# A change to a kernel

A Trainium2 kernel in raw Bass. Each change is traced through the code before it is run; then its result is given, and at the end why.

## The inputs

From the reference program:

~~~python
D_MODEL = 1024
BATCH = 1
SEQ = 1024
DEPTH = 2
N_EVEN = (DEPTH + 1) // 2
N_ODD = DEPTH // 2
HEAD_DIM = 64
ATTN_HEADS = D_MODEL // (2 * HEAD_DIM)
ATTN_KV_HEADS = max(1, ATTN_HEADS // 4)
WINDOW = 128
ATTN_BLOCK = 128
SSM_D_INNER = D_MODEL // 2
SSM_HEAD_DIM = 64
SSM_HEADS = SSM_D_INNER // SSM_HEAD_DIM
SSM_GROUPS = 2
SSM_D_STATE = 128
SSM_CONV = 4
SSM_CHUNK = 128
SSM_CONV_CH = SSM_D_INNER + 2 * SSM_GROUPS * SSM_D_STATE
Q_COLS = ATTN_HEADS * HEAD_DIM
KV_COLS = ATTN_KV_HEADS * HEAD_DIM
MIX_WIDTH = Q_COLS + SSM_D_INNER
IN_COLS = Q_COLS + 2 * KV_COLS + SSM_D_INNER + SSM_CONV_CH + SSM_HEADS
CONV_CH = D_MODEL
CONV_KERNEL = 31
MOE_GROUPS = 4
MOE_EXPERTS_PER_GROUP = 8
MOE_EXPERTS = MOE_GROUPS * MOE_EXPERTS_PER_GROUP
MOE_TOP_K = 2
EXPERT_FF = D_MODEL // 2
MOE_BLOCK = 128
RMS_EPS = 1e-6
LN_EPS = 1e-5
kernel_name = 'hybrid_swa_ssd_conformer_hmoe'
~~~

The reference program's inputs, by name, type and shape:

~~~text
x: float32 [1, 1024, 1024]
mix_norm_g: float32 [1, 1024]
w_in: float32 [1, 1024, 2312]
q_norm_g: float32 [1, 64]
k_norm_g: float32 [1, 64]
attn_sinks: float32 [1, 8]
ssm_conv_w: float32 [1, 4, 1024]
ssm_conv_b: float32 [1, 1024]
ssm_dt_bias: float32 [1, 8]
ssm_a_log: float32 [1, 8]
ssm_d: float32 [1, 8]
ssm_out_norm_g: float32 [1, 512]
w_out: float32 [1, 1024, 1024]
conv_norm_g: float32 [1, 1024]
conv_w_pw1: float32 [1, 1024, 2048]
conv_b_pw1: float32 [1, 2048]
conv_w_dw: float32 [1, 31, 1024]
conv_b_dw: float32 [1, 1024]
conv_ln_g: float32 [1, 1024]
conv_ln_b: float32 [1, 1024]
conv_w_pw2: float32 [1, 1024, 1024]
conv_b_pw2: float32 [1, 1024]
moe_norm_g: float32 [2, 1024]
moe_w_group: float32 [2, 1024, 4]
moe_b_group: float32 [2, 4]
moe_w_expert: float32 [2, 1024, 32]
moe_b_expert: float32 [2, 4, 8]
moe_w_gate_up: float32 [2, 32, 1024, 1024]
moe_w_down: float32 [2, 32, 512, 1024]
~~~

## The kernel

This version passes the check below. Parts that the changes do not touch are left out, as marked.

~~~python
from contextlib import ExitStack
import numpy as np
import concourse.bass as bass
import concourse.mybir as mybir
from concourse.alu_op_type import AluOpType as ALU
F32 = mybir.dt.float32
I32 = mybir.dt.int32
BF16 = mybir.dt.bfloat16
ACT = mybir.ActivationFunctionType
AX = mybir.AxisListType
P = 128
D = 1024
T = 1024
NT = T // P
KD = D // P
DH = 64
NH = 8
NKV = 2
NS = 8
DI = 512
# ... lines 21 to 27 stand in the diff
NG, EG = 4, 8
NE = NG * EG
FF = 512
KF = FF // P
NR = NG + NE
NEG = -1.0e30
RMS_EPS = 1e-6
LN_EPS = 1e-5
MAX_OVER = NE
TB = 32
# ... lines 38 to 46 left out
    def __init__(self, eng, sem, per=None):
        self.eng, self.sem, self.per, self.base, self.n = eng, sem, per, 0, 0
# ... lines 49 to 51 left out
        self.base, self.n = turn * self.per, 0
# ... lines 53 to 56 left out
def at(i, n=1):
    return bass.ds(i, n)
# ... lines 59 to 61 left out
def semaphores(nc, ctx, suffix=""):
# ... lines 63 to 74 left out
    def make(name):
        made.append(ctx.enter_context(nc.semaphore(name + suffix)))
        return made[-1]
    return make
class Trunk:
    def __init__(self, nc, ins, out):
        self.nc, self.i, self.out = nc, ins, out
    def build(self):
        nc = self.nc
        with ExitStack() as ctx:
            self.ctx = ctx
            sb = lambda name, shape, dt=F32: ctx.enter_context(nc.sbuf_tensor(name, shape, dt))
            self.x = sb("x_res", [P, NT, D])
            self.ident = sb("ident", [P, P])
            self.upper = sb("upper", [P, P])
# ... lines 90 to 98 stand in the diff
            self.ybuf = nc.dram_tensor("y_rows", (2 * T, D), F32).ap()
# ... lines 100 to 136 stand in the diff
        kd = sb("kd", [P, NKV, 2, DH])
        qT = sb("qT", [P, 4, P])
        kT = sb("kT", [P, NKV, 2, P])
# ... lines 140 to 142 left out
        cb = sb("cb", [P, KC, SCONV - 1 + P])
        cv = sb("cv", [P, KC, P])
        sx = sb("sx", [P, KC, P])
# ... lines 146 to 157 left out
        acum = sb("acum", [P, NS])
# ... lines 159 to 162 left out
        cbm = sb("cbm", [P, 2, P])
        xdt = sb("xdt", [P, NS, DH])
        xde = sb("xde", [P, NS, DH])
        xskip = sb("xskip", [P, DI])
        btm = sb("btm", [P, 2 * P])
# ... lines 168 to 180 stand in the diff
        xb_turned, cb_done, scored, rows_done, probs_turned = sem("xb_turned"), sem("cb_done"), sem("scored"), sem("rows_done"), sem("probs_turned")
        pv_done, y_done, y_turned, o_done = sem("pv_done"), sem("y_done"), sem("y_turned"), sem("o_done")
        q_out, kv_out, z_out, x0_out, x1_out = sem("q_out"), sem("kv_out"), sem("z_out"), sem("x0_out"), sem("x1_out")
        qT_ready, xb_out, cb_out, s_out, rows_out, pT_ready = sem("qT_ready"), sem("xb_out"), sem("cb_out"), sem("s_out"), sem("rows_out"), sem("pT_ready")
        pv_out, y_out, yT_ready, x_added = sem("pv_out"), sem("y_out"), sem("yT_ready"), sem("x_added")
        qk_squared, qk_summed, qk_rstd, qk_normed = sem("qk_squared"), sem("qk_summed"), sem("qk_rstd"), sem("qk_normed")
# ... lines 187 to 190 left out
        y2_ready, y_squared, y_rstd, ycat_ready = sem("y2_ready"), sem("y_squared"), sem("y_rstd"), sem("ycat_ready")
        halo_ready, s_masked = sem("halo_ready"), sem("s_masked")
        v_ready, mask_ready = sem("v_ready"), sem("mask_ready")
        dve_link, act_link, pool_link = sem("dve_link"), sem("act_link"), sem("pool_link")
# ... lines 195 to 201 stand in the diff
            turn(NT - 1, 1, False, False, NT // 2 - 1)
# ... lines 203 to 258 stand in the diff
                pool.wait_ge(kv_out, c + 1)
                pool.tensor_tensor(t_dt[:, 0, :], kvd[:, 256:264], dt_bias[:], ALU.add).then_inc(t_dt_ready, 1)
# ... lines 261 to 264 left out
            def dt_and_rows(c, p):
                pool.tensor_tensor(dt[:, p, :], t_dt[:, 3, :], t_dt[:, 2, :], ALU.add).then_inc(dt_ready, 1)
                pool.wait_ge(dt_ready, c + 1)
                link(pool.tensor_tensor(a[:], dt[:, p, :], a_coef[:], ALU.mult))
                pool.tensor_tensor(ua[:], upper[:, :].unsqueeze(1).to_broadcast([P, NS, P]),
                                   a[:, :].unsqueeze(2).to_broadcast([P, NS, P]), ALU.mult).then_inc(ua_ready, 1)
# ... lines 271 to 276 stand in the diff
                pool.wait_ge(dec_ready, c + 1)
                pool.wait_ge(cb_out, c + 1)
                pool.tensor_tensor(mt[:, 0:4, :], dec[:, 0:4, :], cbm[:, 0:1, :].to_broadcast([P, 4, P]), ALU.mult).then_inc(mt_ready, 1)
                pool.tensor_tensor(mt[:, 4:8, :], dec[:, 4:8, :], cbm[:, 1:2, :].to_broadcast([P, 4, P]), ALU.mult).then_inc(mt_ready, 1)
                pool.wait_ge(xb_out, 2 * c + 2)
                pool.tensor_tensor(xde[:], xdt[:], se[:, 1, :].unsqueeze(2).to_broadcast([P, NS, DH]), ALU.mult).then_inc(xde_ready, 1)
                if nxt:
# ... lines 284 to 287 left out
                    take_wait()
                    pool.tensor_copy(v[:, 1 - p, :], kvd[:, P:2 * P]).then_inc(v_ready, 1)
# ... lines 290 to 296 stand in the diff
                pool.tensor_tensor(y_r[:], y_r[:], mhalf[:, 0:1], ALU.pow).then_inc(y_rstd, 1)
                if nxt:
                    assert link.n == TURN_LINKS_POOL, link.n
            TURN_LINKS_POOL = 4
# ... lines 301 to 337 stand in the diff
                    act.wait_ge(v_ready, c)
# ... lines 339 to 345 stand in the diff
            def x_evacuate(c, p, half):
                done, out = (x0_projected, x0_out) if half == 0 else (x1_projected, x1_out)
                bank = PJ1 if half == 0 else PJ0
                act.wait_ge(done, c + 1)
# ... lines 350 to 358 left out
            def silus(c, p):
# ... lines 360 to 366 left out
                act.activation(sx[:, :, :], cv[:], ACT.Silu).then_inc(sx_ready, 1)
            link = Link(act, act_link, 2)
# ... lines 369 to 379 stand in the diff
                for j in range(4):
                    act.activation(s[:, g, j, :], s[:, g, j, :], ACT.Exp, bias=nm[:, g, j:j + 1],
                                   accum_out=den[:, g, j:j + 1]).then_inc(probs_ready, 1)
# ... lines 383 to 387 left out
            def turn(c, p, nxt, nxt2, it):
# ... lines 389 to 409 left out
                act.activation(xskip[:], y2[:], ACT.Square, accum_out=y_ss[:]).then_inc(y_squared, 1)
                if nxt:
                    x_evacuate(c + 1, 1 - p, 1)
                    silus(c + 1, 1 - p)
# ... lines 414 to 430 stand in the diff
                for g in range(NKV):
                    ins = dve.tensor_scalar(kd[:, g, :, :], kvd[:, g * DH:(g + 1) * DH].unsqueeze(1).to_broadcast([P, 2, DH]),
                                            qk_r[:, 8 + g:9 + g], None, ALU.mult)
                ins.then_inc(qk_normed, 1)
            def convolve(c, p, half):
                dve.wait_ge(x0_out if half == 0 else x1_out, c + 1)
# ... lines 437 to 445 stand in the diff
                    if j < SCONV - 1:
                        dve.wait_ge(conv_done, 32 * c + 16 * half + 4 * (j + 1))
            def halo(c, p):
# ... lines 449 to 463 stand in the diff
                for b in range(2):
                    dve.tensor_tensor(s[:, g, 2 * b:2 * b + 2, :], ps[:, S4 + b, :].rearrange("p (j q) -> p j q", j=2),
                                      mask[:, p:p + 1, :].to_broadcast([P, 2, 2 * P]), ALU.add).then_inc(s_masked, 1)
                dve.wait_ge(s_masked, 4 * c + 2 * g + 2)
                dve.tensor_reduce(m[:, g, :], s[:, g, :, :], AX.X, ALU.max).then_inc(s_out, 1)
                dve.wait_ge(s_out, 2 * c + g + 1)
                link(dve.tensor_tensor(m[:, g, :].rearrange("p (b j) -> p b j", b=2), m[:, g, :].rearrange("p (b j) -> p b j", b=2),
                                       sinks[:, 4 * g:4 * g + 4].rearrange("p (j b) -> p b j", b=2), ALU.max))
# ... lines 472 to 493 stand in the diff
                dve.wait_ge(rows_done, c + 1)
                for g, bank in ((0, B7), (1, B6)):
                    rows = ps[:, bank, :].rearrange("p (h l) -> p h l", h=4)
# ... lines 497 to 524 left out
                dve.tensor_tensor(state[:], hd(ps[:, B7, :]), state[:], ALU.add).then_inc(y_out, 1)
                link(dve.tensor_tensor(y[:], y[:], hd(xskip[:]), ALU.add))
                dve.wait_ge(zs_ready, c + 1)
# ... lines 528 to 550 stand in the diff
                pe.wait_ge(hn_ready, c + 1)
# ... lines 552 to 581 stand in the diff
                    r = slice(DH * (h % 2), DH * (h % 2) + DH)
                    mm = pe.matmul(ps[:, S4 + h % 2, (h % 4 // 2) * 256:(h % 4 // 2) * 256 + 256], qT[r, h // 2, :],
                                   kT[r, g, :, :].rearrange("p s t -> p (s t)"), start=True, stop=True)
                mm.then_inc(scored, 1)
            def turn_probs(c, g):
                pe.wait_ge(probs_ready, 8 * c + 4 * g + 4)
                for slot in range(2):
# ... lines 589 to 595 stand in the diff
                for j in range(4):
                    pe.transpose(ps[:, S4, j * P:(j + 1) * P], qn[:, j * P:(j + 1) * P], ident[:])
                for g in range(NKV):
                    mm = pe.transpose(ps[:, S5, g * P:(g + 1) * P], kd[:, g, :, :].rearrange("p a d -> p (a d)"), ident[:])
                mm.then_inc(qk_turned, 1)
                if nxt:
# ... lines 602 to 621 stand in the diff
                pe.wait_ge(s_out, 2 * c + 1)
# ... lines 623 to 649 left out
                for g in range(2):
                    mm = pe.matmul(ps[:, B7, g * 256:(g + 1) * 256], btm[:, g * P:(g + 1) * P], xde[:, 4 * g:4 * g + 4, :].rearrange("p h d -> p (h d)"), start=True, stop=True)
                mm.then_inc(y_done, 1)
# ... lines 653 to 672 stand in the diff
    w_router, b_router, g_moe = k.w_router[layer], k.b_router[layer], k.g_moe[layer]
# ... lines 674 to 678 left out
    with ExitStack() as ctx:
        sb = lambda name, shape, dt=F32: ctx.enter_context(nc.sbuf_tensor(f"{name}{layer}", shape, dt))
        sem = semaphores(nc, ctx, str(layer))
# ... lines 682 to 689 left out
        ss, rstd = sb("m_ss", [P, NT]), sb("m_rstd", [P, NT])
# ... lines 691 to 745 left out
        squared, rstd_ready, h_ready, x_turned, x_copied = sem("m_squared"), sem("m_rstd_ready"), sem("m_h_ready"), sem("m_turned"), sem("m_copied")
        h_stored = [sem("h_stored0_"), sem("h_stored1_")]
        scaled, routed, consts = sem("m_scaled"), sem("m_routed"), sem("m_consts")
# ... lines 749 to 758 left out
        turned, xT_ready, gu_done, silu_ready, hh_ready = sem("e_turned"), sem("xT_ready"), sem("gu_done"), sem("silu_ready"), sem("hh_ready")
# ... lines 760 to 769 left out
        LOGITS, TABLE, RANKS, TOTALS = 4, 5, 6, 7
# ... lines 771 to 860 left out
        @block.gpsimd
# ... lines 862 to 868 stand in the diff
            pool.tensor_tensor(rstd[:], ss[:], mhalf[:, 0:NT], ALU.pow).then_inc(rstd_ready, 1)
# ... lines 870 to 874 left out
            link(pool.affine_select(out=strict[:], in_=strict[:], compare_op=ALU.is_gt, fill=0.0, base=0,
                                    pattern=[[1, P]], channel_multiplier=-1))
# ... lines 877 to 1203 left out
def conformer(k):
    nc, x, ident, mhalf, ps, I = k.nc, k.x, k.ident, k.mhalf, k.ps, k.i
    PE_TAPS = 5
    DVE_TAPS = TAPS - PE_TAPS
    CT = D // P
    with ExitStack() as outer:
# ... lines 1210 to 1215 left out
        with ExitStack() as ctx:
# ... lines 1217 to 1232 left out
            with ExitStack() as c1:
# ... lines 1234 to 1245 left out
                def _(sp):
                    col = lambda name: I[name].rearrange("a (k p) -> p (a k)", p=P)
                    with nc.allow_non_contiguous_dma(reason="per-channel vectors"):
# ... lines 1249 to 1251 left out
                        for c in range(CT):
                            sp.dma_start(taps[:, c, :], I["conv_w_dw"][0, :, c * P:(c + 1) * P].rearrange("j p -> p j")).then_inc(small_loaded, 16)
                    sp.dma_start(b_pw2[:], I["conv_b_pw2"][0, :].partition_broadcast(P)).then_inc(small_loaded, 16)
# ... lines 1255 to 1260 stand in the diff
                        if i:
                            act.wait_ge(squared, i)
                        act.activation(sq[:], x[:, i, :], ACT.Square, accum_out=ss[:, i:i + 1]).then_inc(squared, 1)
# ... lines 1264 to 1270 left out
                    def turn(i, p, more):
                        pool.wait_ge(h_ready, i + 1)
                        pool.tensor_tensor(x[:, at(i), :], x[:, at(i), :], b_pw2[:, :].unsqueeze(1), ALU.add).then_inc(biased, 1)
# ... lines 1274 to 1276 left out
                    def turn(i, p, more):
                        pe.wait_ge(h_ready, i + 1)
                        for j in range(KD):
                            mm = pe.transpose(ps[:, 2 * p + j // 4, (j % 4) * P:(j % 4 + 1) * P], h[:, p, j * P:(j + 1) * P], ident[:])
                        mm.then_inc(turned, 1)
# ... lines 1282 to 1290 left out
                    def turn(i, p, more):
                        dve.wait_ge(turned, i + 1)
                        for half in range(2):
                            dve.tensor_tensor(hT[:, 4 * half:4 * half + 4, bass.ds(i * P, P)], ps[:, 2 * p + half, :].rearrange("p (k t) -> p k t", k=4),
                                              g_c[:, 4 * half:4 * half + 4].unsqueeze(2).to_broadcast([P, 4, P]), ALU.mult).then_inc(hT_ready, 1)
                        if more:
                            normalise(i + 2, p)
# ... lines 1298 to 1324 left out
                    def project(c, p, it):
                        pe.wait_ge(w_loaded[p], it * 32 + 32)
                        pe.wait_ge(u_ready, c * 2 + 2)
                        for bank, w in ((2, wg), (0, wa)):
                            if bank == 0:
                                pe.wait_ge(conv_ready, c * 2 + 2)
                            for half in range(2):
                                for j in range(KD):
                                    mm = pe.matmul(ps[:, 4 * p + bank + half, :], w[:, p, j, :], hT[:, j, 512 * half:512 * half + 512],
                                                   start=(j == 0), stop=(j == KD - 1))
                                mm.then_inc(proj, 1)
                    def convolve(c, p):
                        pe.wait_ge(u_ready, c * 2 + 6)
                        pe.wait_ge(diag_ready, c + 1)
                        for half in range(2):
                            for n in range(PE_TAPS):
                                j = DVE_TAPS + n
                                mm = pe.matmul(ps[:, 4 * p + half, :], diag[:, p, n, :], u[:, p, j + 512 * half:j + 512 * half + 512],
                                               start=(n == 0), stop=(n == PE_TAPS - 1))
                            mm.then_inc(pe_tapped, 1)
# ... lines 1345 to 1454 left out
                def turn(i, p, more):
                    if more:
                        pool.wait_ge(rs_ready, i + 1)
                        pool.sem_inc(waited, 1)
                        if not isinstance(i, int) or i + 2 < NT:
                            stage(i + 2, p)
                        root(i + 1)
# ... lines 1462 to 1475 left out
                def project(i, p, half):
                    for j in range(CT):
                        mm = pe.matmul(ps[:, 4 + 2 * p + half, :], yT[:, p, j, :], w_pw2[:, j, 512 * half:512 * half + 512], start=(j == 0), stop=(j == CT - 1))
                    mm.then_inc(pw2_done, 1)
                turn_conv(0, 0)
                turn_back(0)
                def turn(i, p, more):
                    if more:
                        pe.wait_ge(un_ready, i * 2 + 2)
                        turn_conv(i + 1, 1 - p)
                    pe.wait_ge(yT_ready, i * CT + CT)
                    pe.wait_ge(x_added, i * 2 + 2)
                    project(i, p, 0)
                    if more:
                        turn_back(i + 1)
                    project(i, p, 1)
# ... lines 1492 to 1505 left out
                def turn(i, p, more):
                    if more:
                        act.wait_ge(turned2, i + 1)
                        normalise(i + 1)
                        silu(i + 1, 1 - p)
# ... lines 1511 to 1526 left out
                def turn(i, p, more):
                    if more:
                        statistics(i + 1)
                    for half in range(2):
                        dve.wait_ge(pw2_done, i * 2 + half + 1)
                        dve.tensor_tensor(x[:, at(i), 512 * half:512 * half + 512], ps[:, 4 + 2 * p + half:5 + 2 * p + half, :],
                                          x[:, at(i), 512 * half:512 * half + 512], ALU.add).then_inc(x_added, 1)
# ... lines 1534 to 1552 left out
~~~

## The check

Each version is built for the chip and then run in the instruction-level simulator with its race detector on. The run must end, and the outputs must be finite and agree with the reference within bounds. A version can fail by a data race, a semaphore race, a deadlock, NaN or inf, wrong values, a read of memory that it has not written, or a refusal by the build. The simulator fills memory that was never written with NaN and refuses most reads of bytes that still belong to an earlier tile.

## Change 1, to the kernel above

~~~diff
--- before.py
+++ after.py
@@ -21,7 +21,7 @@
 CONV_CH = 1024
 SCONV = 4
 KC = CONV_CH // P
-Q0, K0, Z0, X0, DT0 = 0, 512, 768, 1280, 2304
+Q0, K0, DT0, Z0, X0 = 0, 512, 768, 776, 1288
 IN_COLS = 2312
 TAPS = 31
 HALO = TAPS - 1
@@ -90,9 +90,7 @@
             self.ones = sb("ones", [P, P])
             self.mhalf = sb("mhalf", [P, 16])
             self.ps = ctx.enter_context(nc.psum_tensor("ps", [P, 8, 512], F32))
-            self.w_router = [sb(f"w_router{n}", [P, KD, NR]) for n in range(2)]
-            self.b_router = [sb(f"b_router{n}", [P, NR]) for n in range(2)]
-            self.g_moe = [sb(f"g_moe{n}", [P, KD]) for n in range(2)]
+            self.w_router, self.b_router, self.g_moe = [], [], []
             self.router_loaded = ctx.enter_context(nc.semaphore("router_loaded"))
             self.token_slot = nc.dram_tensor("token_slot", (MAX_OVER * P, 1), I32).ap()
             self.hbuf = nc.dram_tensor("h_rows", (T, D), F32).ap()
@@ -100,37 +98,45 @@
             self.dma_sems = [{n: ctx.enter_context(nc.semaphore(f"{n}_{layer}")) for n in (
                 "table_made", "gathered0", "gathered1", "gathered2", "stored0", "stored1", "stored2", "stored3",
                 "over_gathered", "over_stored")} for layer in range(2)]
+            self.w_router.append(sb("w_router0", [P, KD, NR]))
+            self.b_router.append(sb("b_router0", [P, NR]))
+            self.g_moe.append(sb("g_moe0", [P, KD]))
             mixer(self)
+            self.w_router.append(sb("w_router1", [P, KD, NR]))
+            self.b_router.append(sb("b_router1", [P, NR]))
+            self.g_moe.append(sb("g_moe1", [P, KD]))
             moe(self, 0)
             conformer(self)
             moe(self, 1)
+def load_router(k, sp, n):
+    I = k.i
+    with k.nc.allow_non_contiguous_dma(reason="router weights and a gain by channel"):
+        sp.dma_start(k.w_router[n][:, :, 0:NG], I["moe_w_group"][n].rearrange("(k p) n -> p k n", p=P)).then_inc(k.router_loaded, 16)
+        sp.dma_start(k.w_router[n][:, :, NG:NR], I["moe_w_expert"][n].rearrange("(k p) n -> p k n", p=P)).then_inc(k.router_loaded, 16)
+        sp.dma_start(k.g_moe[n][:], I["moe_norm_g"][n].rearrange("(k p) -> p k", p=P)).then_inc(k.router_loaded, 16)
+        sp.dma_start(k.b_router[n][:, 0:NG], I["moe_b_group"][n].partition_broadcast(P)).then_inc(k.router_loaded, 16)
+        sp.dma_start(k.b_router[n][:, NG:NR], I["moe_b_expert"][n].rearrange("g e -> (g e)").partition_broadcast(P)).then_inc(k.router_loaded, 16)
 def mixer(k):
     nc, x, ident, upper, ones, mhalf, ps = k.nc, k.x, k.ident, k.upper, k.ones, k.mhalf, k.ps
     I = k.i
+    G_IN, CONV_B, CONV_W, G_SSM, G_QK, ROWS = 0, 1, 2, 6, 7, 8
     with ExitStack() as ctx:
         sb = lambda name, shape, dt=F32: ctx.enter_context(nc.sbuf_tensor(name, shape, dt))
         sem = semaphores(nc, ctx)
         w_in = sb("w_in_sb", [P, KD, IN_COLS])
         w_out = sb("w_out_sb", [P, KD, D])
-        g_in = sb("g_in", [P, KD])
-        g_cat = sb("g_cat", [P, KD])
-        g_q = sb("g_q", [P, 1])
-        g_k = sb("g_k", [P, 1])
+        par = sb("m_par", [P, KD, ROWS])
         sinks = sb("sinks", [P, NH])
-        conv_w = sb("conv_w", [P, KC, SCONV])
-        conv_b = sb("conv_b", [P, KC])
         dt_bias = sb("dt_bias", [P, NS])
         a_coef = sb("a_coef", [P, NS])
         d_skip = sb("d_skip", [P, NS])
         mask = sb("mask", [P, 2, 2 * P])
-        prev_mask = sb("prev_mask", [P, P])
         ss = sb("ss", [P, NT])
         rstd = sb("rstd", [P, NT])
         hn = sb("hn", [P, D])
         hT = hn[:, :].rearrange("p (k t) -> p k t", k=KD)
         q_raw = sb("q_raw", [P, NH * DH])
         kvd = sb("kvd", [P, 264])
-        sq = sb("sq", [P, 640])
         qk_ss = sb("qk_ss", [P, 10])
         qk_r = sb("qk_r", [P, 10])
         qn = q_raw
@@ -168,13 +174,17 @@
         state = sb("state", [P, NS, DH])
         y = sb("y", [P, NS, DH])
         y2 = y[:, :, :].rearrange("p h d -> p (h d)")
+        sq_q, sq_k = y2, kd[:, 0, :, :].rearrange("p a d -> p (a d)")
         y_ss = sb("y_ss", [P, 1])
         y_r = sb("y_r", [P, 1])
         ycat = sb("ycat", [P, D])
-        yT = ycat[:, :].rearrange("p (k t) -> p k t", k=KD)
-        x_loaded, w_loaded, small_loaded = sem("x_loaded"), sem("w_loaded"), sem("small_loaded")
+        yT = sb("m_yT", [P, KD, P])
+        rows = ycat[0:ROWS, :]
+        x0_loaded, x_loaded, small_loaded = sem("x0_loaded"), sem("x_loaded"), sem("small_loaded")
+        wq_loaded, wkv_loaded, wz_loaded, wx_loaded = sem("wq_loaded"), sem("wkv_loaded"), sem("wz_loaded"), [sem("wx0_loaded"), sem("wx1_loaded")]
+        rows_loaded, rows_turned, par_ready = sem("m_rows_loaded"), sem("m_rows_turned"), sem("m_par_ready")
         wo_loaded = sem("wo_loaded")
-        consts, act_consts = sem("consts"), sem("act_consts")
+        consts, ident_ready, act_consts = sem("consts"), sem("ident_ready"), sem("act_consts")
         x_squared, rstd_ready, hn_ready, hT_ready = sem("x_squared"), sem("rstd_ready"), sem("hn_ready"), sem("hT_ready")
         hn_turned, qk_turned, q_projected, kv_projected = sem("hn_turned"), sem("qk_turned"), sem("q_proj"), sem("kv_proj")
         z_projected, x0_projected, x1_projected = sem("z_proj"), sem("x0_proj"), sem("x1_proj")
@@ -195,7 +205,9 @@
         waited = sem("waited")
         PJ0, PJ1, TR, S4, S5, B6, B7 = 0, 1, 2, 4, 5, 6, 7
         def turns(eng, turn):
-            with eng.Fori(0, NT // 2 - 1) as it:
+            turn(0, 0, True, True, 0)
+            turn(1, 1, True, True, 0)
+            with eng.Fori(1, NT // 2 - 1) as it:
                 for p in range(2):
                     turn(it * 2 + p, p, True, True, it)
             turn(NT - 2, 0, True, False, NT // 2 - 1)
@@ -203,56 +215,55 @@
         block = ctx.enter_context(nc.Block())
         @block.sync
         def _(sp):
-            sp.dma_start(x[:, :, :], I["x"].rearrange("b (c p) d -> p (b c) d", p=P)).then_inc(x_loaded, 16)
+            tiles = I["x"].rearrange("b (c p) d -> p (b c) d", p=P)
             w = I["w_in"].rearrange("a (k p) n -> p (a k) n", p=P)
-            for kk in range(0, KD, 2):
-                sp.dma_start(w_in[:, kk:kk + 2, :], w[:, kk:kk + 2, :]).then_inc(w_loaded, 16)
+            sp.dma_start(x[:, 0, :], tiles[:, 0, :]).then_inc(x0_loaded, 16)
+            sp.dma_start(w_in[:, :, Q0:K0], w[:, :, 0:512]).then_inc(wq_loaded, 16)
+            sp.dma_start(w_in[:, :, K0:DT0], w[:, :, 512:768]).then_inc(wkv_loaded, 16)
+            sp.dma_start(w_in[:, :, DT0:Z0], w[:, :, 2304:2312]).then_inc(wkv_loaded, 16)
+            sp.dma_start(w_in[:, :, Z0:X0], w[:, :, 768:1280]).then_inc(wz_loaded, 16)
+            for half in range(2):
+                sp.dma_start(w_in[:, :, X0 + 512 * half:X0 + 512 * half + 512], w[:, :, 1280 + 512 * half:1792 + 512 * half]).then_inc(wx_loaded[half], 16)
+            sp.dma_start(x[:, 1:NT, :], tiles[:, 1:NT, :]).then_inc(x_loaded, 16)
             sp.dma_start(w_out[:, :, :], I["w_out"].rearrange("a (k p) n -> p (a k) n", p=P)).then_inc(wo_loaded, 16)
-            with nc.allow_non_contiguous_dma(reason="router weights and a gain by channel"):
-                for n in range(2):
-                    sp.dma_start(k.w_router[n][:, :, 0:NG], I["moe_w_group"][n].rearrange("(k p) n -> p k n", p=P)).then_inc(k.router_loaded, 16)
-                    sp.dma_start(k.w_router[n][:, :, NG:NR], I["moe_w_expert"][n].rearrange("(k p) n -> p k n", p=P)).then_inc(k.router_loaded, 16)
-                    sp.dma_start(k.g_moe[n][:], I["moe_norm_g"][n].rearrange("(k p) -> p k", p=P)).then_inc(k.router_loaded, 16)
-                    sp.dma_start(k.b_router[n][:, 0:NG], I["moe_b_group"][n].partition_broadcast(P)).then_inc(k.router_loaded, 16)
-                    sp.dma_start(k.b_router[n][:, NG:NR], I["moe_b_expert"][n].rearrange("g e -> (g e)").partition_broadcast(P)).then_inc(k.router_loaded, 16)
+            load_router(k, sp, 0)
         @block.gpsimd
         def _(pool):
             link = Link(pool, pool_link)
             pool.memset(ident[:], 0.0).then_inc(consts, 1)
             pool.memset(upper[:], 1.0).then_inc(consts, 1)
-            pool.memset(ones[:], 1.0).then_inc(consts, 1)
             pool.memset(mhalf[:], -0.5).then_inc(consts, 1)
             pool.memset(mask[:], 0.0).then_inc(consts, 1)
-            pool.memset(prev_mask[:], 0.0).then_inc(consts, 1)
+            pool.wait_ge(consts, 4)
+            pool.affine_select(out=ident[:], in_=ident[:], compare_op=ALU.not_equal, fill=1.0, base=0,
+                               pattern=[[-1, P]], channel_multiplier=1).then_inc(ident_ready, 1)
+            pool.affine_select(out=upper[:], in_=upper[:], compare_op=ALU.is_ge, fill=0.0, base=0,
+                               pattern=[[1, P]], channel_multiplier=-1).then_inc(consts, 1)
+            pool.memset(ones[:], 1.0).then_inc(consts, 1)
             pool.memset(state[:], 0.0).then_inc(consts, 1)
             pool.memset(kT[:], 0.0).then_inc(consts, 1)
+            def rstd_of(n0, n1):
+                link(pool.tensor_scalar(ss[:, n0:n1], ss[:, n0:n1], 1.0 / D, RMS_EPS, ALU.mult, ALU.add))
+                pool.tensor_tensor(rstd[:, n0:n1], ss[:, n0:n1], mhalf[:, n0:n1], ALU.pow).then_inc(rstd_ready, 1)
+            pool.wait_ge(x_squared, 1)
+            rstd_of(0, 1)
             pool.memset(v[:], 0.0).then_inc(consts, 1)
             pool.memset(cb[:], 0.0).then_inc(consts, 1)
-            pool.memset(g_cat[:], 1.0).then_inc(consts, 1)
-            pool.wait_ge(consts, 11)
             aff = dict(fill=NEG, base=0, pattern=[[-1, P]], channel_multiplier=1)
-            pool.affine_select(out=ident[:], in_=ident[:], compare_op=ALU.not_equal, fill=1.0, base=0,
-                               pattern=[[-1, P]], channel_multiplier=1).then_inc(consts, 1)
-            pool.affine_select(out=upper[:], in_=upper[:], compare_op=ALU.is_ge, fill=0.0, base=0,
-                               pattern=[[1, P]], channel_multiplier=-1).then_inc(consts, 1)
             pool.affine_select(out=mask[:, 0, 0:P], in_=mask[:, 0, 0:P], compare_op=ALU.is_ge, **aff).then_inc(consts, 1)
             pool.affine_select(out=mask[:, 1, P:2 * P], in_=mask[:, 1, P:2 * P], compare_op=ALU.is_ge, **aff).then_inc(consts, 1)
             pool.memset(mask[:, 0, P:2 * P], NEG).then_inc(consts, 1)
             seen = dict(fill=NEG, base=0, pattern=[[1, P]], channel_multiplier=-1)
             pool.affine_select(out=mask[:, 1, 0:P], in_=mask[:, 1, 0:P], compare_op=ALU.is_gt, **seen).then_inc(consts, 1)
-            pool.affine_select(out=prev_mask[:], in_=prev_mask[:], compare_op=ALU.is_gt, **seen).then_inc(consts, 1)
-            pool.wait_ge(consts, 18)
-            pool.wait_ge(x_squared, NT)
-            link(pool.tensor_scalar(ss[:], ss[:], 1.0 / D, RMS_EPS, ALU.mult, ALU.add))
-            pool.tensor_tensor(rstd[:], ss[:], mhalf[:, 0:NT], ALU.pow).then_inc(rstd_ready, 1)
-            pool.wait_ge(small_loaded, 16 * 15)
+            pool.wait_ge(consts, 14)
+            pool.wait_ge(small_loaded, 16 * 4)
             pool.wait_ge(act_consts, 1)
             link(pool.tensor_scalar(a_coef[:], a_coef[:], -1.0, None, ALU.mult))
             pool.sem_inc(mask_ready, 1)
             def take_wait():
                 pool.sem_inc(waited, 1)
             def qk_rstd_and_dt(c):
-                pool.wait_ge(qk_summed, c + 1)
+                pool.wait_ge(qk_summed, 2 * c + 2)
                 take_wait()
                 link(pool.tensor_scalar(qk_r[:], qk_ss[:], 1.0 / DH, RMS_EPS, ALU.mult, ALU.add))
                 pool.tensor_tensor(qk_r[:], qk_r[:], mhalf[:, 0:10], ALU.pow).then_inc(qk_rstd, 1)
@@ -271,6 +282,8 @@
             qk_rstd_and_dt(0)
             dt_and_rows(0, 0)
             pool.tensor_copy(v[:, 0, :], kvd[:, P:2 * P]).then_inc(v_ready, 1)
+            pool.wait_ge(x_squared, NT)
+            rstd_of(1, NT)
             first = link.n
             def turn(c, p, nxt, nxt2, it):
                 link.base, link.n = c * TURN_LINKS_POOL + first, 0
@@ -290,7 +303,7 @@
                 if p == 0:
                     pool.wait_ge(s_out, 2 * c + 2)
                     take_wait()
-                    pool.tensor_copy(mask[:, 0, P:2 * P], prev_mask[:]).then_inc(mask_ready, 1)
+                    pool.tensor_copy(mask[:, 0, P:2 * P], mask[:, 1, 0:P]).then_inc(mask_ready, 1)
                 pool.wait_ge(y_squared, c + 1)
                 take_wait()
                 link(pool.tensor_scalar(y_r[:], y_ss[:], 1.0 / DI, RMS_EPS, ALU.mult, ALU.add))
@@ -301,37 +314,31 @@
             turns(pool, turn)
         @block.scalar
         def _(act):
-            act.wait_ge(consts, 18)
-            col = lambda name, n: I[name].rearrange("a (k p) -> p (a k)", p=P)
-            with nc.allow_non_contiguous_dma(reason="small per-channel vectors"):
-                small = [(g_in[:], col("mix_norm_g", D)),
-                         (g_cat[:, 4:8], col("ssm_out_norm_g", DI)),
-                         (g_q[0:DH, :], I["q_norm_g"].rearrange("a d -> d a")),
-                         (g_q[DH:P, :], I["q_norm_g"].rearrange("a d -> d a")),
-                         (g_k[0:DH, :], I["k_norm_g"].rearrange("a d -> d a")),
-                         (g_k[DH:P, :], I["k_norm_g"].rearrange("a d -> d a")),
-                         (conv_b[:], col("ssm_conv_b", CONV_CH))]
-                small += [(conv_w[:, :, j], I["ssm_conv_w"][0, j, :].rearrange("(k p) -> p k", p=P)) for j in range(SCONV)]
-                for dst, name in ((sinks, "attn_sinks"), (dt_bias, "ssm_dt_bias"), (a_coef, "ssm_a_log"), (d_skip, "ssm_d")):
-                    small.append((dst[:], I[name][0, :].partition_broadcast(P)))
-                for dst, src in small:
-                    act.dma_start(dst, src).then_inc(small_loaded, 16)
-            act.wait_ge(x_loaded, 16)
+            for row, name, n in ((G_IN, "mix_norm_g", 1), (CONV_B, "ssm_conv_b", 1)):
+                act.dma_start(rows[row:row + 1, :], I[name]).then_inc(rows_loaded, 16)
+            act.dma_start(rows[CONV_W:CONV_W + SCONV, :], I["ssm_conv_w"][0]).then_inc(rows_loaded, 16)
+            for n in range(2):
+                act.dma_start(rows[G_SSM:G_SSM + 1, DI * n:DI * n + DI], I["ssm_out_norm_g"]).then_inc(rows_loaded, 16)
+                act.dma_start(rows[G_QK:G_QK + 1, DH * n:DH * n + DH], I["q_norm_g"]).then_inc(rows_loaded, 16)
+                act.dma_start(rows[G_QK:G_QK + 1, P + DH * n:P + DH * n + DH], I["k_norm_g"]).then_inc(rows_loaded, 16)
             cb_flat = sx[:, :, :].rearrange("p k t -> p (k t)")
-            for i in range(NT):
+            def square(i):
                 if i:
                     act.wait_ge(x_squared, i)
-                act.activation(cb_flat, x[:, i, :], ACT.Square,
-                               accum_out=ss[:, i:i + 1]).then_inc(x_squared, 1)
-            act.wait_ge(small_loaded, 16 * 15)
-            act.activation(a_coef[:], a_coef[:], ACT.Exp).then_inc(act_consts, 1)
+                act.activation(cb_flat, x[:, i, :], ACT.Square, accum_out=ss[:, i:i + 1]).then_inc(x_squared, 1)
+            act.wait_ge(x0_loaded, 16)
+            square(0)
+            for dst, name in ((sinks, "attn_sinks"), (dt_bias, "ssm_dt_bias"), (a_coef, "ssm_a_log"), (d_skip, "ssm_d")):
+                act.dma_start(dst[:], I[name][0, :].partition_broadcast(P)).then_inc(small_loaded, 16)
             def q_evacuate(c):
                 act.wait_ge(q_projected, c + 1)
                 if not (isinstance(c, int) and c == 0):
                     act.wait_ge(qk_turned, c)
                 act.activation(q_raw[:], ps[:, PJ0, :], ACT.Copy).then_inc(q_out, 1)
                 act.wait_ge(q_out, c + 1)
-                act.activation(sq[:, 0:512], q_raw[:], ACT.Square).then_inc(qk_squared, 1)
+                if not (isinstance(c, int) and c < 2):
+                    act.wait_ge(ycat_ready, c - 1)
+                act.activation(sq_q, q_raw[:], ACT.Square).then_inc(qk_squared, 1)
             def kv_evacuate(c):
                 act.wait_ge(kv_projected, c + 1)
                 if not (isinstance(c, int) and c == 0):
@@ -339,7 +346,9 @@
                     act.wait_ge(dt_ready, c)
                 act.activation(kvd[:], ps[:, PJ1, 0:264], ACT.Copy).then_inc(kv_out, 1)
                 act.wait_ge(kv_out, c + 1)
-                act.activation(sq[:, 512:640], kvd[:, 0:P], ACT.Square).then_inc(qk_squared, 1)
+                if not (isinstance(c, int) and c == 0):
+                    act.wait_ge(qk_turned, c)
+                act.activation(sq_k, kvd[:, 0:P], ACT.Square).then_inc(qk_squared, 1)
             def z_evacuate(c):
                 act.wait_ge(z_projected, c + 1)
                 act.activation(z[:], ps[:, PJ0, :], ACT.Copy).then_inc(z_out, 1)
@@ -369,11 +378,17 @@
             link.begin(0)
             q_evacuate(0)
             kv_evacuate(0)
+            act.wait_ge(small_loaded, 16 * 4)
+            act.activation(a_coef[:], a_coef[:], ACT.Exp).then_inc(act_consts, 1)
             softplus(0)
             z_evacuate(0)
-            act.wait_ge(consts, 18)
+            act.wait_ge(consts, 14)
             x_evacuate(0, 0, 0)
             x_evacuate(0, 0, 1)
+            act.wait_ge(x_loaded, 16)
+            for i in range(1, NT):
+                square(i)
+            act.wait_ge(x_squared, NT)
             silus(0, 0)
             def probs(c, g):
                 act.wait_ge(maxed, 2 * c + g + 1)
@@ -414,17 +429,17 @@
             turns(act, turn)
         @block.vector
         def _(dve):
-            dve.wait_ge(rstd_ready, 1)
             def normalise(c, p):
                 dve.tensor_scalar(hn[:, :].unsqueeze(1), x[:, at(c), :], rstd[:, at(c)], None, ALU.mult).then_inc(hn_ready, 1)
             def hT_evacuate(c, p):
                 dve.wait_ge(hn_turned, c + 1)
                 for half in range(2):
                     dve.tensor_tensor(hT[:, 4 * half:4 * half + 4, :], ps[:, TR + half, :].rearrange("p (k t) -> p k t", k=4),
-                                      g_in[:, 4 * half:4 * half + 4].unsqueeze(2).to_broadcast([P, 4, P]), ALU.mult).then_inc(hT_ready, 1)
+                                      par[:, 4 * half:4 * half + 4, G_IN:G_IN + 1].to_broadcast([P, 4, P]), ALU.mult).then_inc(hT_ready, 1)
             def qk_norm(c):
                 dve.wait_ge(qk_squared, 2 * c + 2)
-                dve.tensor_reduce(qk_ss[:], sq[:].rearrange("p (h d) -> p h d", d=DH), AX.X, ALU.add).then_inc(qk_summed, 1)
+                dve.tensor_reduce(qk_ss[:, 0:NH], sq_q.rearrange("p (h d) -> p h d", d=DH), AX.X, ALU.add).then_inc(qk_summed, 1)
+                dve.tensor_reduce(qk_ss[:, NH:NH + NKV], sq_k.rearrange("p (h d) -> p h d", d=DH), AX.X, ALU.add).then_inc(qk_summed, 1)
                 dve.wait_ge(qk_rstd, c + 1)
                 dve.tensor_tensor(qn[:].rearrange("p (h d) -> p h d", d=DH), q_raw[:].rearrange("p (h d) -> p h d", d=DH),
                                   qk_r[:, 0:8].unsqueeze(2).to_broadcast([P, NH, DH]), ALU.mult).then_inc(qk_normed, 1)
@@ -437,9 +452,9 @@
                 tiles = range(4 * half, 4 * half + 4)
                 for j in range(SCONV):
                     for t in tiles:
-                        src, w = cb[:, t, j:j + P], conv_w[:, t, j:j + 1]
+                        src, w = cb[:, t, j:j + P], par[:, t, CONV_W + j:CONV_W + j + 1]
                         if j == 0:
-                            ins = dve.tensor_scalar(cv[:, t, :], src, w, conv_b[:, t:t + 1], ALU.mult, ALU.add)
+                            ins = dve.tensor_scalar(cv[:, t, :], src, w, par[:, t, CONV_B:CONV_B + 1], ALU.mult, ALU.add)
                         else:
                             ins = dve.scalar_tensor_tensor(out=cv[:, t, :], in0=src, scalar=w, in1=cv[:, t, :], op0=ALU.mult, op1=ALU.add)
                         ins.then_inc(conv_done, 1)
@@ -449,15 +464,20 @@
                 dve.wait_ge(conv_done, 32 * (c + 1))
                 dve.tensor_copy(cb[:, :, 0:SCONV - 1], cb[:, :, P:P + SCONV - 1]).then_inc(halo_ready, 1)
             link = Link(dve, dve_link)
+            dve.wait_ge(rows_turned, 1)
+            dve.tensor_copy(par[:], ps[:, S4, 0:KD * ROWS].rearrange("p (k n) -> p k n", k=KD)).then_inc(par_ready, 1)
+            dve.wait_ge(rstd_ready, 1)
             normalise(0, 0)
-            dve.wait_ge(small_loaded, 16 * 15)
+            dve.wait_ge(par_ready, 1)
             hT_evacuate(0, 0)
             qk_norm(0)
             convolve(0, 0, 0)
             convolve(0, 0, 1)
             halo(0, 0)
             dve.wait_ge(x1_projected, 1)
+            dve.wait_ge(rstd_ready, 2)
             normalise(1, 1)
+            dve.wait_ge(small_loaded, 16 * 4)
             BEFORE, TURN = 0, 13
             def scores(c, p, g):
                 dve.wait_ge(scored, 2 * c + g + 1)
@@ -472,22 +492,38 @@
                 dve.tensor_tensor(sinkm[:, g, :].rearrange("p (b j) -> p b j", b=2), sinks[:, 4 * g:4 * g + 4].rearrange("p (j b) -> p b j", b=2),
                                   m[:, g, :].rearrange("p (b j) -> p b j", b=2), ALU.subtract).then_inc(sinkm_ready, 1)
                 dve.tensor_scalar(nm[:, g, :], m[:, g, :], -1.0, None, ALU.mult).then_inc(maxed, 1)
+            def yT_evacuate(c):
+                dve.wait_ge(y_turned, c + 1)
+                if not (isinstance(c, int) and c == 0):
+                    dve.wait_ge(o_done, 2 * c)
+                dve.tensor_copy(yT[:, 0:4, :], ps[:, TR, :].rearrange("p (k t) -> p k t", k=4)).then_inc(yT_ready, 1)
+                dve.tensor_tensor(yT[:, 4:8, :], ps[:, TR + 1, :].rearrange("p (k t) -> p k t", k=4),
+                                  par[:, 4:8, G_SSM:G_SSM + 1].to_broadcast([P, 4, P]), ALU.mult).then_inc(yT_ready, 1)
+            def add_to_x(c):
+                for half, bank in ((0, PJ1), (1, B7)):
+                    dve.wait_ge(o_done, 2 * c + half + 1)
+                    dve.tensor_tensor(x[:, at(c), 512 * half:512 * half + 512], ps[:, bank:bank + 1, :],
+                                      x[:, at(c), 512 * half:512 * half + 512], ALU.add).then_inc(x_added, 1)
             def turn(c, p, nxt, nxt2, it):
                 link.base, link.n = c * TURN + BEFORE, 0
                 if nxt:
                     hT_evacuate(c + 1, 1 - p)
                 dve.wait_ge(qk_turned, c + 1)
-                dve.tensor_scalar(qT[:], ps[:, S4, :].rearrange("p (j q) -> p j q", j=4), g_q[:, 0:1], DH ** -0.5, ALU.mult, ALU.mult).then_inc(qT_ready, 1)
-                dve.tensor_scalar(kT[:, :, p, :], ps[:, S5, 0:256].rearrange("p (j q) -> p j q", j=2), g_k[:, 0:1], None, ALU.mult).then_inc(qT_ready, 1)
+                dve.tensor_scalar(qT[:], ps[:, S4, :].rearrange("p (j q) -> p j q", j=4), par[:, 0, G_QK:G_QK + 1], DH ** -0.5, ALU.mult, ALU.mult).then_inc(qT_ready, 1)
+                dve.tensor_scalar(kT[:, :, p, :], ps[:, S5, 0:256].rearrange("p (j q) -> p j q", j=2), par[:, 1, G_QK:G_QK + 1], None, ALU.mult).then_inc(qT_ready, 1)
+                if not (isinstance(c, int) and c < 2):
+                    add_to_x(c - 2)
+                if not (isinstance(c, int) and c == 0):
+                    yT_evacuate(c - 1)
+                dve.wait_ge(cb_done, c + 1)
+                link(dve.tensor_copy(acum[:], ps[:, B6, 256:264]))
+                dve.tensor_tensor(cbm[:], ps[:, B6, 0:256].rearrange("p (g l) -> p g l", g=2),
+                                  upper[:, :].unsqueeze(1).to_broadcast([P, 2, P]), ALU.mult).then_inc(cb_out, 1)
                 dve.wait_ge(xb_turned, c + 1)
                 dve.wait_ge(dt_ready, c + 1)
                 xs = ps[:, TR, :].rearrange("p (h d) -> p h d", d=DH)
                 link(dve.tensor_tensor(xskip[:].rearrange("p (h d) -> p h d", d=DH), xs, d_skip[:].unsqueeze(2).to_broadcast([P, NS, DH]), ALU.mult))
                 dve.tensor_tensor(xdt[:], xs, dt[:, p, :].unsqueeze(2).to_broadcast([P, NS, DH]), ALU.mult).then_inc(xb_out, 1)
-                dve.wait_ge(cb_done, c + 1)
-                link(dve.tensor_copy(acum[:], ps[:, B6, 256:264]))
-                dve.tensor_tensor(cbm[:], ps[:, B6, 0:256].rearrange("p (g l) -> p g l", g=2),
-                                  upper[:, :].unsqueeze(1).to_broadcast([P, 2, P]), ALU.mult).then_inc(cb_out, 1)
                 if p == 0:
                     dve.wait_ge(mask_ready, it + 1)
                 scores(c, p, 0)
@@ -528,23 +564,18 @@
                 dve.tensor_tensor(y2[:], y[:].rearrange("p h d -> p (h d)"), zs[:], ALU.mult).then_inc(y2_ready, 1)
                 dve.wait_ge(y_rstd, c + 1)
                 dve.tensor_scalar(ycat[:, DI:D], y2[:], y_r[:], None, ALU.mult).then_inc(ycat_ready, 1)
-                if nxt:
-                    convolve(c + 1, 1 - p, 1)
-                    halo(c + 1, 1 - p)
-                dve.wait_ge(y_turned, c + 1)
-                for half in range(2):
-                    dve.tensor_tensor(yT[:, 4 * half:4 * half + 4, :], ps[:, TR + half, :].rearrange("p (k t) -> p k t", k=4),
-                                      g_cat[:, 4 * half:4 * half + 4].unsqueeze(2).to_broadcast([P, 4, P]), ALU.mult).then_inc(yT_ready, 1)
                 if nxt2:
                     dve.wait_ge(x1_projected, c + 2)
                     normalise(c + 2, p)
-                dve.wait_ge(o_done, c + 1)
-                for half in range(2):
-                    dve.tensor_tensor(x[:, at(c), 512 * half:512 * half + 512], ps[:, S4 + half:S4 + half + 1, :],
-                                      x[:, at(c), 512 * half:512 * half + 512], ALU.add).then_inc(x_added, 1)
+                if nxt:
+                    convolve(c + 1, 1 - p, 1)
+                    halo(c + 1, 1 - p)
                 if nxt:
                     assert link.n == TURN, link.n
             turns(dve, turn)
+            add_to_x(NT - 2)
+            yT_evacuate(NT - 1)
+            add_to_x(NT - 1)
         @block.tensor
         def _(pe):
             def turn_hn(c, p):
@@ -552,30 +583,38 @@
                 for j in range(KD):
                     mm = pe.transpose(ps[:, TR + j // 4, (j % 4) * P:(j % 4 + 1) * P], hn[:, j * P:(j + 1) * P], ident[:])
                 mm.then_inc(hn_turned, 1)
-            def project(c, p, bank, n0, n1, done, at0=0, last=True):
+            def project(c, p, bank, n0, n1, done):
                 for j in range(KD):
-                    mm = pe.matmul(ps[:, bank, at0:at0 + n1 - n0], hT[:, j, :], w_in[:, j, n0:n1], start=(j == 0), stop=(j == KD - 1))
-                if last:
-                    mm.then_inc(done, 1)
+                    mm = pe.matmul(ps[:, bank, 0:n1 - n0], hT[:, j, :], w_in[:, j, n0:n1], start=(j == 0), stop=(j == KD - 1))
+                mm.then_inc(done, 1)
             def project_x(c, p, half, bank, done):
                 for t in range(4 * half, 4 * half + 4):
                     for j in range(KD):
                         mm = pe.matmul(ps[:, bank, (t % 4) * P:(t % 4 + 1) * P], w_in[:, j, X0 + t * P:X0 + (t + 1) * P], hT[:, j, :],
                                        start=(j == 0), stop=(j == KD - 1))
                 mm.then_inc(done, 1)
-            pe.wait_ge(consts, 18)
+            pe.wait_ge(ident_ready, 1)
+            pe.wait_ge(rows_loaded, 16 * 9)
+            for j in range(KD):
+                n = ROWS if j < 2 else G_QK
+                mm = pe.transpose(ps[:, S4, j * ROWS:j * ROWS + n], rows[0:n, j * P:(j + 1) * P], ident[0:n, 0:n])
+            mm.then_inc(rows_turned, 1)
             turn_hn(0, 0)
             pe.wait_ge(hT_ready, 2)
-            pe.wait_ge(w_loaded, 64)
+            pe.wait_ge(wq_loaded, 16)
             project(0, 0, PJ0, Q0, K0, q_projected)
-            project(0, 0, PJ1, K0, Z0, kv_projected, last=False)
-            project(0, 0, PJ1, DT0, IN_COLS, kv_projected, at0=256)
+            pe.wait_ge(wkv_loaded, 32)
+            project(0, 0, PJ1, K0, Z0, kv_projected)
+            pe.wait_ge(wz_loaded, 16)
             pe.wait_ge(q_out, 1)
             project(0, 0, PJ0, Z0, X0, z_projected)
+            pe.wait_ge(wx_loaded[0], 16)
             pe.wait_ge(kv_out, 1)
             project_x(0, 0, 0, PJ1, x0_projected)
+            pe.wait_ge(wx_loaded[1], 16)
             pe.wait_ge(z_out, 1)
             project_x(0, 0, 1, PJ0, x1_projected)
+            pe.wait_ge(consts, 14)
             pe.wait_ge(wo_loaded, 16)
             def scores(c, g):
                 for h in range(4 * g, 4 * g + 4):
@@ -589,7 +628,20 @@
                     for j in range(4):
                         mm = pe.transpose(ps[:, TR + slot, j * P:(j + 1) * P], s[:, g, j, slot * P:(slot + 1) * P], ident[:])
                 mm.then_inc(probs_turned, 1)
+            def turn_y(c):
+                pe.wait_ge(ycat_ready, c + 1)
+                pe.wait_ge(pv_out, 2 * c + 2)
+                for j in range(KD):
+                    mm = pe.transpose(ps[:, TR + j // 4, (j % 4) * P:(j % 4 + 1) * P], ycat[:, j * P:(j + 1) * P], ident[:])
+                mm.then_inc(y_turned, 1)
+            def project_out(c):
+                pe.wait_ge(yT_ready, 2 * c + 2)
+                for half, bank in ((0, PJ1), (1, B7)):
+                    for j in range(KD):
+                        mm = pe.matmul(ps[:, bank, :], yT[:, j, :], w_out[:, j, 512 * half:512 * half + 512], start=(j == 0), stop=(j == KD - 1))
+                    mm.then_inc(o_done, 1)
             def turn(c, p, nxt, nxt2, it):
+                first, second = isinstance(c, int) and c == 0, isinstance(c, int) and c < 2
                 if nxt:
                     turn_hn(c + 1, 1 - p)
                 pe.wait_ge(qk_normed, 2 * c + 2)
@@ -602,20 +654,26 @@
                     pe.wait_ge(x1_out, c + 1)
                     pe.wait_ge(hT_ready, 2 * c + 4)
                     project(c + 1, 1 - p, PJ0, Q0, K0, q_projected)
+                if not first:
+                    turn_y(c - 1)
                 pe.wait_ge(sx_ready, c + 1)
-                for t in range(6):
-                    mm = pe.transpose(ps[:, TR + t // 4, (t % 4) * P:(t % 4 + 1) * P], sx[:, t, :], ident[:])
-                mm.then_inc(xb_turned, 1)
                 pe.wait_ge(ua_ready, c + 1)
                 for g in range(2):
                     pe.matmul(ps[:, B6, g * P:(g + 1) * P], sx[:, 4 + g, :], sx[:, 6 + g, :], start=True, stop=True)
                 pe.matmul(ps[:, B6, 256:264], upper[:], a[:], start=True, stop=True).then_inc(cb_done, 1)
                 pe.wait_ge(qT_ready, 2 * c + 2)
                 scores(c, 0)
+                if not first:
+                    pe.wait_ge(yT_ready, 2 * c)
+                for t in range(6):
+                    mm = pe.transpose(ps[:, TR + t // 4, (t % 4) * P:(t % 4 + 1) * P], sx[:, t, :], ident[:])
+                mm.then_inc(xb_turned, 1)
                 if nxt:
                     pe.wait_ge(x0_out, c + 1)
-                    project(c + 1, 1 - p, PJ1, K0, Z0, kv_projected, last=False)
-                    project(c + 1, 1 - p, PJ1, DT0, IN_COLS, kv_projected, at0=256)
+                if not second:
+                    pe.wait_ge(x_added, 2 * c - 2)
+                if nxt:
+                    project(c + 1, 1 - p, PJ1, K0, Z0, kv_projected)
                 pe.wait_ge(cb_out, c + 1)
                 pe.matmul(ps[:, B7, :], ones[:], ua[:, 0:4, :].rearrange("p h l -> p (h l)"), start=True, stop=True)
                 pe.matmul(ps[:, B6, :], ones[:], ua[:, 4:8, :].rearrange("p h l -> p (h l)"), start=True, stop=True).then_inc(rows_done, 1)
@@ -653,20 +711,14 @@
                 if nxt:
                     pe.wait_ge(z_out, c + 2)
                     project_x(c + 1, 1 - p, 1, PJ0, x1_projected)
-                pe.wait_ge(ycat_ready, c + 1)
-                pe.wait_ge(pv_out, 2 * c + 2)
-                for j in range(KD):
-                    mm = pe.transpose(ps[:, TR + j // 4, (j % 4) * P:(j % 4 + 1) * P], ycat[:, j * P:(j + 1) * P], ident[:])
-                mm.then_inc(y_turned, 1)
-                pe.wait_ge(yT_ready, 2 * c + 2)
-                pe.wait_ge(y_out, c + 1)
-                for half in range(2):
-                    for j in range(KD):
-                        mm = pe.matmul(ps[:, S4 + half, :], yT[:, j, :], w_out[:, j, 512 * half:512 * half + 512], start=(j == 0), stop=(j == KD - 1))
-                mm.then_inc(o_done, 1)
-                if nxt:
-                    pe.wait_ge(x_added, 2 * c + 2)
+                    pe.wait_ge(x0_out, c + 2)
+                if not first:
+                    pe.wait_ge(y_out, c + 1)
+                    project_out(c - 1)
             turns(pe, turn)
+            turn_y(NT - 1)
+            pe.wait_ge(x_added, 2 * NT - 2)
+            project_out(NT - 1)
 def moe(k, layer):
     nc, x, ident, upper, ones, mhalf, ps, I = k.nc, k.x, k.ident, k.upper, k.ones, k.mhalf, k.ps, k.i
     PAD = 1 << 16
@@ -862,7 +914,7 @@
         def _(pool):
             link = Link(pool, pool_link)
             pool.memset(pad[:], PAD).then_inc(consts, 1)
-            pool.wait_ge(k.router_loaded, 16 * 5 * 2)
+            pool.wait_ge(k.router_loaded, 16 * 5 * (layer + 1))
             pool.tensor_tensor(w_router[:, :, :], w_router[:, :, :], g_moe[:, :].unsqueeze(2).to_broadcast([P, KD, NR]), ALU.mult).then_inc(scaled, 1)
             pool.wait_ge(squared, NT)
             link(pool.tensor_scalar(ss[:], ss[:], 1.0 / D, RMS_EPS, ALU.mult, ALU.add))
@@ -1255,6 +1307,7 @@
                     for p in range(2):
                         load_w(sp, p, p)
                     sp.dma_start(w_pw2[:, :, :], I["conv_w_pw2"].rearrange("a (k p) n -> p (a k) n", p=P)).then_inc(pw2_loaded, 16)
+                    load_router(k, sp, 1)
                 @block.scalar
                 def _(act):
                     for i in range(NT):
~~~

### Trace

1. The hunks, in order.
   - Column map: `Q0, K0, DT0, Z0, X0 = 0, 512, 768, 776, 1288`; dt moves next to V in `w_in`.
   - Router tensors: layer 1's are allocated after `mixer`; `load_router` is split out, and `moe` waits `80*(layer+1)`.
   - Parameters: `g_in`, `g_cat`, `g_q`, `g_k`, `conv_w`, `conv_b` become `par` [P,8,8], filled by DMA rows in `ycat[0:8]`, PE transposes into bank S4 and a DVE copy.
   - Scratch: `sq` becomes `sq_q` (over `y`) and `sq_k` (over `kd`); `prev_mask` goes; `yT` gets its own buffer.
   - Turns 0 and 1 are peeled; the Fori starts at 1.
   - SP: split weight loads with new semaphores. Pool: `consts` renumbered to 14, `rstd_of` split.
   - ACT: row loads, `square(0)` early, the other squares late.
   - DVE: `yT_evacuate(c-1)` and `add_to_x(c-2)` deferred; cb before xb; normalise before convolve.
   - PE: `turn_y(c-1)` and `project_out(c-1)` deferred; output banks move from S4/S5 to PJ1/B7.
   - Conformer: `load_router(k, sp, 1)`.

2. Column map. `project(..., PJ1, K0, Z0, ...)` covers 512..776, which is 264 columns: K 128, V 128, dt 8. The loads put source 512:768 at 512, 2304:2312 at 768, 768:1280 at 776 and 1280+512*half at 1288+512*half. The last ends at 2312 = `IN_COLS`. `wkv_loaded` receives two DMAs, and PE waits for 32. `kvd[:, 256:264]` is dt as before, so this closes.

3. Row loads. `rows_loaded` gets 1+1 from the first loop, 1 for the conv weights, and 2*3 from the second loop: 9 DMAs, against the wait `16 * 9`. G_IN, CONV_B and rows 2..5 are 1024 wide. G_SSM is written at 0:512 and 512:1024. Row G_QK=7 is written at 0:64, 128:192, 64:128 and 192:256, so only columns 0:256 of it are written.

4. Transposes of the rows.
   `n = ROWS if j < 2 else G_QK`
   `pe.transpose(ps[:, S4, j * ROWS:j * ROWS + n], rows[0:n, ...], ident[0:n, 0:n])`
   j=0 writes columns 0..7 and j=1 writes 8..15. j=2 has n=7 and writes 16..22; j=3 writes 24..30; j=7 writes 56..62. The SBUF reads are all of written bytes: for j=0,1 row 7 is present at 0:256, and for j≥2 row 7 is not read. `ident_ready` covers ident.

5. Are all 64 columns of S4 written before DVE copies them? The copy is `dve.tensor_copy(par[:], ps[:, S4, 0:KD * ROWS]...)`, covering columns 0..63. Columns 23, 31, 39, 47, 55 and 63 were written by none of the eight transposes. Bank S4 has no earlier user among the printed lines: PE's first instructions in this block are these transposes, and `mixer` is the first stage built. No memset of `ps` is printed in the changed constants. The PSUM page says a `first_mm` write clears bits and leaves data it does not name, so the transposes give those columns no value. The copy therefore reads six never-written columns on all 128 partitions, on every schedule. It waits only for `rows_turned`, which those transposes satisfy.

6. Are those par entries used later? They are `par[:, 2..7, 7]`. The uses are `par[:, 0, G_QK]`, `par[:, 1, G_QK]`, rows 0, 1 and 2..5 over all k, and row 6 at k 4..7. None reads the six entries, so final values would not be spoiled. The read itself remains.

7. `consts`. Four memsets precede `wait_ge(consts, 4)`. Then upper gives 5, ones 6, state 7, kT 8, v 9, cb 10, and the four mask operations 14. ident goes to `ident_ready`. ACT, Pool and PE wait for 14. `mhalf` is inside the first four, ahead of `rstd_of(0, 1)`. Counts agree.

8. Opening deadlock? ACT: `square(0)` needs `x0_loaded`. Pool then gives `rstd_ready` 1, DVE normalises 0, PE turns it, and q and kv are projected and evacuated. ACT's `act_consts` follows kv; Pool's `small_loaded` 64 comes from DMAs issued before `q_evacuate(0)`. `softplus(0)` is fed by Pool's dt add. After the x evacuations ACT squares 1..7; Pool waits `x_squared` 8 only after `dt_and_rows(0, 0)`. DVE waits `rstd_ready` 2 after convolve 0, whose inputs precede the squares on ACT. No cycle. `silus(0)` overwrites `sx` only after `x_squared` 8.

9. `sq_q` over `y2`: `q_evacuate(c)` waits `ycat_ready` c-1, so turn c-2's last read of `y2` is over; at c=2 that is count 1. Turn c-2's Square of `y2` precedes `ycat_ready` through `y_squared` and `y_rstd`. Whether DVE's `qk_norm(c+1)` comes before its write of `y` depends on omitted lines. `sq_k` waits `qk_turned` c before overwriting `kd`. Pool's `qk_summed` wait of 2c+2 holds `kd`'s rewrite behind both reductions.

10. Deferred outputs. Turn 0 has no `turn_y`. In turn 1, PE does `turn_y(0)`; DVE's `yT_evacuate(0)` needs `y_turned` 1, and PE needs `yT_ready` 2 before the xb transposes reuse TR. `project_out(0)` ends turn 1 with `o_done` 2. In turn 2, DVE's `add_to_x(0)` needs `o_done` 1 and 2, then `yT_evacuate(1)` needs `o_done` 2. PE waits `x_added` 2 before PJ1 and B7 are rewritten. Turn 4 is the same with `o_done` 6 and `x_added` 6. In turn 7, PE waits `x_added` 12 and project_out(6) raises `o_done` to 14. The tail waits `x_added` 14, DVE's `add_to_x(6)` supplies it, and `project_out(7)` gives 16. No cycle.

11. PJ1 before `project_out(c-1)`: `x0_out` c+2 shows ACT has emptied it. B7: `y_out` c+1 covers the state read. For the removed `x_added` wait at turn end, PE's next `turn_hn` waits for `normalise(c+2)`, which DVE issues after `ycat_ready`, so the earlier turn's bank reads by DVE are past. With no `nxt2`, turn 6 ends on `y_out` 7.

12. `mask_ready`: initial 1, turn 0 makes 2, and turn 2 has it=1 and waits 2; turn 6 has it=3 and waits 4. The Fori runs it=1,2, so c=2..5. Mask half `[1, 0:P]` is only read after setup. Closed.

13. SBUF: removed in the mixer are `sq` 2560, `prev_mask` 512, router 1 about 1328 and the small vectors; added are `yT` 4096 and `par` 256. The sum does not grow. Router 1 loads in the conformer and moe(1) waits 160; moe(0) waits 80, exactly its five DMAs.

14. Weighing. The orderings traced hold where printed. One fault is certain on every schedule: the DVE copy of S4 columns 0..63 reads six columns no instruction wrote. The check names a read of unwritten memory as a failure. NaN carried into `par` is the next closest description. Some chance of passing remains, since those entries are never consumed and the copy may go unflagged. The forecast is the unwritten read, first met at the start of the mixer.

Verdict before the run: it reads memory that it has not written, or goes out of bounds (chance of passing: 38 in 100).

### Result

The version read memory that it had not written, or went out of bounds.

~~~text
RuntimeError: Attempt to read data for psum tensor ps (id: 1) accessed memory that's partially uninitialized
~~~

## Trying a fix

Step 5 found it: the unwritten part of `ps` in the message is columns 23, 31, 39, 47, 55 and 63 of bank S4. The copy to `par` must read only what the transposes wrote; step 6 shows that nothing consumes the other entries, so they need no value.

~~~diff
--- before.py
+++ after.py
@@ -466,8 +466,10 @@
             link = Link(dve, dve_link)
             dve.wait_ge(rows_turned, 1)
-            dve.tensor_copy(par[:], ps[:, S4, 0:KD * ROWS].rearrange("p (k n) -> p k n", k=KD)).then_inc(par_ready, 1)
+            dve.tensor_copy(par[:, 0:2, :], ps[:, S4, 0:2 * ROWS].rearrange("p (k n) -> p k n", k=2)).then_inc(par_ready, 1)
+            turned_rows = ps[:, S4, 2 * ROWS:KD * ROWS].rearrange("p (k n) -> p k n", k=KD - 2)
+            dve.tensor_copy(par[:, 2:KD, 0:G_QK], turned_rows[:, :, 0:G_QK]).then_inc(par_ready, 1)
             dve.wait_ge(rstd_ready, 1)
             normalise(0, 0)
-            dve.wait_ge(par_ready, 1)
+            dve.wait_ge(par_ready, 2)
             hT_evacuate(0, 0)
             qk_norm(0)
~~~

The first copy reads columns 0 to 15, all written; the second reads seven of every eight columns from 16 on, exactly the spans of the transposes with `n = G_QK`. Both raise `par_ready`, and the wait of 2 covers both before `hT_evacuate(0, 0)` reads `par`. No space is added. The remaining risk is a fault later in the mixer, in the deferred outputs or in the reuse of `y` around omitted lines, which the early stop hid. Chance of passing: 77 in 100.

The patched version passed the check.

The pass confirms that the two copies read only written columns and that `par_ready` counts them; the patched version was not run on a chip. The patch cures the fault: the read is gone, and every entry of `par` that a printed line uses is still filled. It costs one more DVE copy and gives up no part of the change. Filling all of row `G_QK` and transposing `ROWS` rows for each j would be another place, untried.

## Why change 1 failed

The rule that decides the case is the checker's: a read of PSUM such as this copy may cover only elements that some instruction has written, and not bytes that still belong to an earlier tile, whether or not its result is used. Before the change each vector had its own SBUF tensor, filled by DMA (`g_cat` by a memset and a DMA), so no PSUM bank stood between the load and its readers and none had unwritten padding to read.

A chip would likely not be harmed (not run): the PSUM page says unwritten bytes keep old data, and no printed line uses `par[:, 2..7, G_QK]`.

The trace in hindsight. The forecast was right. Step 5 decided it, with the arithmetic of step 4. Step 6 rightly found the extra entries unused in the printed lines.

Recounted and holding: `rows_loaded` 9 DMAs, `consts` 14, `mask_ready` 4 at turn 6, `o_done` 16 at the end.

Step 9 left the order of `qk_norm(c+1)` and the write of `y` to left-out lines. The result settles step 14's doubt whether a copy whose extra values are unused would be flagged: it is. The patched version leaves the places of steps 7 to 13 as they were, and its pass agrees with those steps.

To carry over. When several instructions each write a part of a PSUM region and a later one reads across it, list the elements that each one writes and compare them with the whole range of the read; here the transposes of unequal height left gaps, and padding that nobody uses is still read.
